# A change to a kernel

A Trainium2 kernel in Tile. Each change is traced through the code before it is run; then its result is given, and at the end why.

## The inputs

From the reference program:

~~~python
D_MODEL = 1024
BATCH = 1
SEQ = 1024
DEPTH = 1
CHUNK = 64
EPS = 1e-6
D_MIX = D_MODEL
CONV_K = 4
SSD_HEADS = 8
SSD_HEAD_DIM = 64
SSD_DIM = SSD_HEADS * SSD_HEAD_DIM
SSD_GROUPS = 2
SSD_STATE = 128
SSD_CONV_DIM = SSD_DIM + 2 * SSD_GROUPS * SSD_STATE
ATT_HEADS = 4
ATT_KV_HEADS = 2
ATT_HEAD_DIM = 64
ATT_DIM = ATT_HEADS * ATT_HEAD_DIM
ATT_KV_DIM = ATT_KV_HEADS * ATT_HEAD_DIM
WINDOW = 128
WIN_CHUNKS = WINDOW // CHUNK
GDN_HEADS = 4
GDN_HEAD_K = 64
GDN_HEAD_V = 64
GDN_KDIM = GDN_HEADS * GDN_HEAD_K
GDN_DIM = GDN_HEADS * GDN_HEAD_V
GDN_CONV_DIM = 2 * GDN_KDIM + GDN_DIM
FF = ((8 * D_MODEL // 3 + 255) // 256) * 256
IN_SIZES = (ATT_DIM, ATT_KV_DIM, ATT_KV_DIM,
            SSD_DIM, SSD_CONV_DIM, SSD_HEADS,
            GDN_CONV_DIM, GDN_DIM, GDN_HEADS, GDN_HEADS)
IN_COLS = sum(IN_SIZES)
kernel_name = "hybrid_ssd_swa_gdn_sandwich_block"
_drawn_inputs = setup_inputs
def setup_inputs(seed: int = 0) -> dict:
    key = jax.random.key(seed)
    ks = jax.random.split(key, 24)
    L = DEPTH
    def nrm(k, shape, scale):
        return jax.random.normal(k, shape, jnp.float32) * scale
    def gain(k, shape):
        return 1.0 + 0.05 * jax.random.normal(k, shape, jnp.float32)
    def dt_bias_init(k, shape):
        u = jax.random.uniform(k, shape, jnp.float32, math.log(1e-3), math.log(1e-1))
        dtv = jnp.exp(u)
        return dtv + jnp.log(-jnp.expm1(-dtv))
    def a_log_init(k, shape):
        return jnp.log(jax.random.uniform(k, shape, jnp.float32, 1.0, 16.0))
    return {
        "x": nrm(ks[0], (BATCH, SEQ, D_MODEL), 1.0),
        "pre_mix_norm": gain(ks[1], (L, D_MODEL)),
        "post_mix_norm": gain(ks[2], (L, D_MODEL)),
        "pre_ffn_norm": gain(ks[3], (L, D_MODEL)),
        "post_ffn_norm": gain(ks[4], (L, D_MODEL)),
        "w_in": nrm(ks[5], (L, D_MODEL, IN_COLS), D_MODEL ** -0.5),
        "w_out": nrm(ks[6], (L, D_MIX, D_MODEL), D_MIX ** -0.5),
        "attn_sinks": nrm(ks[7], (L, ATT_HEADS), 0.5),
        "ssd_conv_w": nrm(ks[8], (L, CONV_K, SSD_CONV_DIM), CONV_K ** -0.5),
        "ssd_conv_b": nrm(ks[9], (L, SSD_CONV_DIM), 0.01),
        "ssd_dt_bias": dt_bias_init(ks[10], (L, SSD_HEADS)),
        "ssd_A_log": a_log_init(ks[11], (L, SSD_HEADS)),
        "ssd_D": 1.0 + 0.1 * jax.random.normal(ks[12], (L, SSD_HEADS), jnp.float32),
        "ssd_norm_w": gain(ks[13], (L, SSD_DIM)),
        "gdn_conv_w": nrm(ks[14], (L, CONV_K, GDN_CONV_DIM), CONV_K ** -0.5),
        "gdn_dt_bias": dt_bias_init(ks[15], (L, GDN_HEADS)),
        "gdn_A_log": a_log_init(ks[16], (L, GDN_HEADS)),
        "gdn_norm_w": gain(ks[17], (L, GDN_HEAD_V)),
        "ffn_w_gate": nrm(ks[18], (L, D_MODEL, FF), D_MODEL ** -0.5),
        "ffn_w_up": nrm(ks[19], (L, D_MODEL, FF), D_MODEL ** -0.5),
        "ffn_w_down": nrm(ks[20], (L, FF, D_MODEL), FF ** -0.5),
    }
def setup_inputs(seed=0):
    import zlib
    import numpy as np
    out = dict(_drawn_inputs(seed))
    spreads = {}
    factors = {'attn_sinks': 64.0,
     'ssd_conv_b': 5.464,
     'gdn_dt_bias': 34.68,
     'gdn_norm_w': 3.663,
     'gdn_A_log': 8.0}
    for name, (base, spread) in spreads.items():
        noise = np.random.default_rng([zlib.crc32(name.encode()), seed]).standard_normal(out[name].shape)
        drawn = base * np.exp(spread * noise) if base else spread * noise
        out[name] = __import__('jax').numpy.asarray(drawn.astype(out[name].dtype))
    for name, factor in factors.items():
        out[name] = (out[name] * factor).astype(out[name].dtype)
    return out
~~~

## The kernel

This version passes the check below. Parts that the changes do not touch are left out, as marked.

~~~python
import math
from contextlib import ExitStack
import numpy as np
import concourse.bass as bass
import concourse.tile as tile
from concourse import mybir
F32 = mybir.dt.float32
F32R = mybir.dt.float32r
AF = mybir.ActivationFunctionType
ALU = mybir.AluOpType
PSUM = bass.MemoryType.PSUM
DRAM = bass.MemoryType.DRAM
AX = mybir.AxisListType.X
P = 128
SEQ = 1024
D = 1024
KB = D // P
HT = 512
NT = HT // P
FF = 2816
NF = FF // P
EPS = 1e-6
NEG = -1e30
CHUNKS = (5, 5, 4, 4, 4)
GT = 4
ACTS = 20
KQS = 3
SUBS = 2
SB = 2
EARLY = 2
CG = P // (GT * 16)
CW = 32 // CG
O_AQ, O_AK, O_AV, O_Z, O_X, O_DT, O_G, O_GZ, O_GB, O_GA = (
    0, 256, 384, 512, 1024, 2048, 2056, 2824, 3080, 3084)
INS = ["x", "pre_mix_norm", "post_mix_norm", "pre_ffn_norm", "post_ffn_norm", "w_in", "w_out",
# ... lines 36 to 38 left out
def shape_constants():
    i = np.arange(P)
    ident = np.eye(P, dtype=np.float32)
    upper = (i[:, None] <= i[None, :]).astype(np.float32)
    mask = np.where(i[:, None] <= i[None, :], 0.0, NEG).astype(np.float32)
    ones = np.ones((P, P), np.float32)
    sel = np.zeros((P, 12), np.float32)
    for h in range(12):
        sel[h, h] = sel[12 + h, h] = 1.0
    key = np.arange(2 * P) - P
    dist = np.abs(i[:, None] - key[None, :]).astype(np.float32)
    qc = i[:, None] // 64
    kc = key[None, :] // 64
    ok = (kc <= qc) & (kc >= qc - 2)
    tab = np.where(ok, -dist, NEG)
    return np.concatenate([ident, upper, ones, tab, mask, sel], axis=1).astype(np.float32)
def trunk(ctx, tc, a):
    nc = tc.nc
    dma = nc.sync.dma_start
    act = nc.scalar.activation
    vec, pool, pe = nc.vector, nc.gpsimd, nc.tensor
    stt = vec.scalar_tensor_tensor
    def f32(ap):
        return ap.bitcast(F32)
    perm = ctx.enter_context(tc.tile_pool(name="perm", bufs=1))
    wpool = ctx.enter_context(tc.tile_pool(name="wpool", bufs=3))
    hpool = ctx.enter_context(tc.tile_pool(name="hpool", bufs=1))
    npool = ctx.enter_context(tc.tile_pool(name="npool", bufs=4))
    small = ctx.enter_context(tc.tile_pool(name="small", bufs=3))
    dpool = ctx.enter_context(tc.tile_pool(name="dpool", bufs=1, space=DRAM))
    ps_mm = ctx.enter_context(tc.tile_pool(name="ps_mm", bufs=2, space=PSUM))
    ph1 = ExitStack()
    ps_gd = ph1.enter_context(tc.tile_pool(name="ps_gd", bufs=2, space=PSUM))
    ps_sd = ph1.enter_context(tc.tile_pool(name="ps_sd", bufs=2, space=PSUM))
    ps_at = ph1.enter_context(tc.tile_pool(name="ps_at", bufs=2, space=PSUM))
    banks = {"mm": ps_mm, "gd": ps_gd, "sd": ps_sd, "at": ps_at}
    jpool = [None, None]
    phase, cnt = [1], [0]
    def mx(name, stream="mm"):
        return banks[stream].tile([P, 512], F32, tag=stream, name=name)
    cst = perm.tile([P, 640], F32, name="cst")
    dma(cst[:, 0:128], a["consts"][:, 0:128])
    ident, upper, ones, neg_dist = cst[:, 0:128], cst[:, 128:256], cst[:, 256:384], cst[:, 384:640]
    mhalf = perm.tile([P, 8], F32, name="mhalf")
    pool.memset(mhalf, -0.5)
    ident_r = perm.tile([P, P], F32R, name="ident_r")
    mask_r = perm.tile([P, P], F32R, name="mask_r")
    sel_r = perm.tile([24, 12], F32R, name="sel_r")
    ncol = perm.tile([P, 24], F32, name="ncol")
    wconv = perm.tile([P, 14, 5], F32, name="wconv")
    row12 = perm.tile([P, 2, 12], F32, name="row12")
    dskip = perm.tile([P, 8], F32, name="dskip")
    sinks = perm.tile([P, 4], F32, name="sinks")
    arow = perm.tile([P, 12], F32, name="arow")
    def load_columns():
        nw = cpool.tile([P, HT + 3], F32, tag="cb", name="nw_in")
        pool.memset(nw[0:24, 0:P], 1.0)
        dma(nw[0:8, 0:P], a["pre_mix_norm"][0].rearrange("(k p) -> k p", p=P))
        dma(nw[8:16, 0:P], a["pre_ffn_norm"][0].rearrange("(k p) -> k p", p=P))
        dma(nw[18:22, 0:P], a["ssd_norm_w"][0].rearrange("(k p) -> k p", p=P))
        for i in range(4):
            dma(nw[22 + i // 2:23 + i // 2, (i % 2) * 64:(i % 2 + 1) * 64], a["gdn_norm_w"])
        pt = mx("pt_ncol", "gd")
        pe.transpose(pt[:, 0:24], nw[0:24, 0:P], ident[0:24, 0:24])
        vec.tensor_copy(ncol[:, 0:22], pt[:, 0:22])
        vec.tensor_scalar(ncol[:, 22:24], pt[:, 22:24], 0.5, None, op0=ALU.mult)
    def load_rest():
        dma(cst[:, 128:], a["consts"][:, 128:640])
        tmp = cpool.tile([P, HT + 3], F32, tag="cb", name="ctmp")
        dma(tmp[:, 0:140], a["consts"][:, 640:780])
        act(out=ident_r, in_=ident, func=AF.Copy)
        act(out=mask_r, in_=tmp[:, 0:128], func=AF.Copy)
        act(out=sel_r, in_=tmp[0:24, 128:140], func=AF.Copy)
        dma(row12[:, 0, 0:8], a["ssd_dt_bias"].to_broadcast([P, 8]))
        dma(row12[:, 0, 8:12], a["gdn_dt_bias"].to_broadcast([P, 4]))
        dma(row12[:, 1, 0:8], a["ssd_A_log"].to_broadcast([P, 8]))
        dma(row12[:, 1, 8:12], a["gdn_A_log"].to_broadcast([P, 4]))
        dma(dskip, a["ssd_D"].to_broadcast([P, 8]))
        dma(sinks, a["attn_sinks"].to_broadcast([P, 4]))
        act(out=arow, in_=row12[:, 1, :], func=AF.Exp)
        pt = mx("pt_conv", "gd")
        for nm, b0, c0 in (("gdn", 8, 0), ("gdn", 11, 384), ("ssd", 0, 0), ("ssd", 4, 512)):
            n = 3 if nm == "gdn" else 4
            cw = cpool.tile([P, HT + 3], F32, tag="cb", name=f"cw_{nm}{c0}")
            if nm == "gdn":
                pool.memset(cw[0:5, 0:n * P], 0.0)
            dma(cw[0:4, 0:n * P], a[f"{nm}_conv_w"][0][:, c0:c0 + n * P])
            if nm == "ssd":
                dma(cw[4:5, 0:n * P], a["ssd_conv_b"][:, c0:c0 + n * P])
            for b in range(n):
                c = 5 * (b0 + b)
                pe.transpose(pt[:, c:c + 5], cw[0:5, b * P:(b + 1) * P], ident[0:5, 0:5])
        act(out=wconv.rearrange("p b k -> p (b k)"), in_=pt[:, 0:70], func=AF.Copy, scale=0.5)
    def bc(ap, n):
        return ap[:, :, None].to_broadcast([ap.shape[0], ap.shape[1], n])
    def rsq(v, n, stream="mm"):
        r = small.tile([P, 8], F32, tag=f"rsq_{stream}", name="rsq")
        pool.tensor_tensor(r[:, 0:n], v, mhalf[:, 0:n], op=ALU.pow)
        return r[:, 0:n]
    def piece(name, parts, kb, zero_to=None):
        out = []
        with tc.high_priority():
            for k0 in range(0, kb, 4):
                n = min(4, kb - k0)
                raw = wpool.tile([P, 4, P], F32, tag="wr", name=f"wr_{name}{k0}")
                if zero_to is not None:
                    pool.memset(raw[:, :, zero_to:], 0.0)
                for lo, src in parts:
                    dma(raw[:, 0:n, lo:lo + src.shape[1]],
                        src[k0 * P:(k0 + n) * P].rearrange("(k p) c -> p k c", p=P))
                hi = wpool.tile([P, 4, P], F32R, tag="wh", name=f"wh_{name}{k0}")
                lo_ = wpool.tile([P, 4, P], F32R, tag="wl", name=f"wl_{name}{k0}")
                act(out=hi[:, 0:n], in_=raw[:, 0:n], func=AF.Copy)
                cnt[0] += 1
                eng = pool if phase[0] == 1 and cnt[0] % 2 else vec
                eng.tensor_tensor(lo_[:, 0:n], raw[:, 0:n], f32(hi[:, 0:n]), op=ALU.subtract)
                out += [(hi[:, k], lo_[:, k]) for k in range(n)]
        return out
    def gemm(ps, wp, hl):
        for k, ((whi, wlo), (hi, lo)) in enumerate(zip(wp, hl)):
            pe.matmul(ps, whi, hi, start=k == 0, stop=False)
            pe.matmul(ps, whi, lo, start=False, stop=False)
            pe.matmul(ps, wlo, hi, start=False, stop=k == len(wp) - 1)
    def split_alloc(name, hp):
        return [(hp.tile([P, HT], F32R, tag="hhi", name=f"hhi_{name}{k}", bufs=KB),
                 hp.tile([P, HT], F32R, tag="hlo", name=f"hlo_{name}{k}", bufs=KB))
                for k in range(KB)]
    def split_T(name, nats, t0, out, wcols, streams=("mm",)):
        n = len(nats)
        s = slice(t0 * P, (t0 + n) * P)
        for i, k0 in enumerate(range(0, KB, NT // n)):
            p = mx(f"tp_{name}{t0}{k0}", streams[i % len(streams)])
            for e in range(NT // n):
                for j in range(n):
                    c = (n * e + j) * P
                    pe.transpose(p[:, c:c + P], nats[j][:, (k0 + e) * P:(k0 + e + 1) * P], ident)
            for e in range(NT // n):
                k = k0 + e
                w = ncol[:, wcols + k:wcols + k + 1]
                q = p[:, n * e * P:n * (e + 1) * P]
                act(out=out[k][0][:, s], in_=q, func=AF.Copy, scale=w)
                stt(out=out[k][1][:, s], in0=q, scalar=w, in1=f32(out[k][0][:, s]),
                    op0=ALU.mult, op1=ALU.subtract)
    def rms_scale(t_nat):
        ss = small.tile([P, 2], F32, tag="ss", name="ss")
        for g in range(2):
            junk = jpool[0].tile([P, 512], mybir.dt.bfloat16, tag=jpool[1], name="junk", bufs=1)
            act(out=junk, in_=t_nat[:, g * 512:(g + 1) * 512], func=AF.Square,
                accum_out=ss[:, g:g + 1])
        return mean_rsq(ss, "mm")
    def mean_rsq(ss, name):
        v = small.tile([P, 1], F32, tag="ssv", name="ssv")
        vec.tensor_tensor(v, ss[:, 0:1], ss[:, 1:2], op=ALU.add)
        vec.tensor_scalar(v, v, 1.0 / D, EPS, op0=ALU.mult, op1=ALU.add)
        return rsq(v, 1)
    w_in = a["w_in"][0]
    x_in = a["x"][0]
    mixd = [dpool.tile([P, D], F32, name=f"mixd{t}") for t in range(2 * NT)]
    x1d = [dpool.tile([P, D], F32, name=f"x1d{t}") for t in range(2 * NT)]
    apool = ph1.enter_context(tc.tile_pool(name="apool", bufs=ACTS))
    kqpool = ph1.enter_context(tc.tile_pool(name="kqpool", bufs=KQS))
    hsm = ph1.enter_context(tc.tile_pool(name="hsm", bufs=2))
    cpool = ph1.enter_context(tc.tile_pool(name="cpool", bufs=2))
    mpool = ph1.enter_context(tc.tile_pool(name="mpool", bufs=1))
    stp = ph1.enter_context(tc.tile_pool(name="stp", bufs=1))
    jpool[:] = [cpool, "junk"]
    carry = stp.tile([P, 14, 3], F32, name="carry")
    S_bd = stp.tile([P, 2, P], F32, name="S_bd")
    pool.memset(S_bd, 0.0)
    ssd_st = stp.tile([P, 8, 64], F32, name="ssd_st")
    def load_norm(h):
        hT = None
        xts = []
        with tc.high_priority():
            for t in range(NT):
                xt = npool.tile([P, D], F32, tag="nat", name=f"x_{h}{t}")
                r0 = h * HT + t * P
                dma(xt, x_in[r0:r0 + P])
                xts.append(xt)
        step = 2 if h == 0 else NT
        for t0 in range(0, NT, step):
            nats = []
            for xt in xts[t0:t0 + step]:
                r = rms_scale(xt)
                vec.tensor_scalar(xt, xt, r, None, op0=ALU.mult)
                nats.append(xt)
            if t0 == 0:
                if h == 0:
                    load_columns()
                hT = split_alloc(f"a{h}", hpool)
            split_T(f"a{h}", nats, t0, hT, 0, ("gd", "sd", "at", "mm") if h == 0 else ("mm",))
        return hT
    def proj(h, hT, name, parts, zero_to=None):
        wp = piece(f"{name}{h}", parts, KB, zero_to)
        ps = ps_mm.tile([P, HT], F32, tag="mm", name=f"mm_{name}{h}")
        gemm(ps, wp, hT)
        return ps
    def conv_block(h, hT, name, col, b, out):
        ps = proj(h, hT, name, [(0, w_in[:, col:col + P])])
        cb = cpool.tile([P, HT + 3], F32, tag="cb", name=f"cb_{name}{h}")
        if h == 0:
            pool.memset(cb[:, 0:3], 0.0)
        else:
            pool.tensor_copy(cb[:, 0:3], carry[:, b, :])
        act(out=cb[:, 3:], in_=ps, func=AF.Copy)
        if h == 0:
            pool.tensor_copy(carry[:, b, :], cb[:, HT:HT + 3])
        u = out
        act(out=u, in_=ps, func=AF.Identity, scale=wconv[:, b, 3:4], bias=wconv[:, b, 4:5])
# ... lines 248 to 252 left out
        stt(out=out, in0=th, scalar=1.0, in1=u, op0=ALU.add, op1=ALU.mult)
    def gate_block(h, hT, name, col, out):
        ps = proj(h, hT, name, [(0, w_in[:, col:col + P])])
        th = cpool.tile([P, HT + 3], F32, tag="cb", name=f"gth_{name}{h}")[:, 0:HT]
        act(out=th, in_=ps, func=AF.Tanh, scale=0.5)
        stt(out=out, in0=th, scalar=1.0, in1=ps, op0=ALU.add, op1=ALU.mult)
    def ablk(name):
        return apool.tile([P, HT], F32, tag="act", name=name)
    def decay_block(h, hT):
        ps = proj(h, hT, "dt", [(0, w_in[:, O_DT:O_DT + 8]), (8, w_in[:, O_GA:O_GA + 4]),
                                (12, w_in[:, O_GB:O_GB + 4])], zero_to=16)
        dT = cpool.tile([P, HT + 3], F32, tag="cb", name=f"dT{h}")[0:16, 0:HT]
# ... lines 265 to 269 left out
        def sm(name, c=12, dt=F32):
            return hsm.tile([P, NT, c], dt, tag=name, name=f"{name}{h}")
        def tmp(name):
            return hsm.tile([P, NT, 12], F32, tag=name, name=f"{name}{h}", bufs=1)
# ... lines 274 to 277 left out
        vec.tensor_scalar(beta, beta, 1.0, 0.5, op0=ALU.add, op1=ALU.mult)
        ay = tmp("ay")
        stt(out=ay, in0=y, scalar=-1.0, in1=y, op0=ALU.mult, op1=ALU.max)
# ... lines 281 to 283 left out
        vec.tensor_scalar(d, e, 2.0, None, op0=ALU.add)
        vec.reciprocal(d, d)
        s = tmp("s")
        vec.tensor_tensor(s, e, d, op=ALU.mult)
        z = tmp("z")
        vec.tensor_tensor(z, s, s, op=ALU.mult)
# ... lines 290 to 293 left out
        stt(out=q, in0=q, scalar=1.0, in1=s, op0=ALU.add, op1=ALU.mult)
        vec.tensor_scalar(y, y, 0.0, None, op0=ALU.max)
        sp = sm("sp")
        stt(out=sp, in0=q, scalar=2.0, in1=y, op0=ALU.mult, op1=ALU.add)
        da = tmp("da")
        stt(out=da, in0=sp, scalar=-1.0, in1=arow[:, None, :].to_broadcast([P, NT, 12]),
            op0=ALU.mult, op1=ALU.mult)
# ... lines 301 to 306 left out
        cs = tmp("cs")
# ... lines 308 to 312 left out
        vec.tensor_tensor(dec, tot3, cs, op=ALU.subtract)
# ... lines 314 to 316 left out
        chl = hsm.tile([P, NT, 24], F32R, tag="chl", name=f"chl{h}", bufs=1)
# ... lines 318 to 322 left out
        csT = hsm.tile([24, HT], F32R, tag="csT", name=f"csT{h}")
# ... lines 324 to 338 left out
    def gdn_pre(h, t, sc, kq):
        n = f"{h}{t}"
        E = mpool.tile([P, 4, P], F32, tag="gE", name=f"gE{n}")
        decay_mats(sc, t, 8, 4, E, f"g{n}")
        tsl = slice(t * P, (t + 1) * P)
# ... lines 344 to 348 left out
        kn = mpool.tile([P, 256], F32, tag="kn", name=f"kn{n}", bufs=GT)
        act(out=kn, in_=pk[:, 0:256], func=AF.Copy)
        sq = mpool.tile([P, HT], F32, tag="sq", name=f"sq{n}").rearrange("p (a b) -> p a b", a=8)
        act(out=sq.rearrange("p a b -> p (a b)"), in_=pk, func=AF.Square)
        def s4(tag, c=4):
            return mpool.tile([P, c], F32, tag=tag, name=f"{tag}{n}", bufs=GT + 1)
        ssq = s4("ssq", 8)
        vec.tensor_reduce(ssq, sq, axis=AX, op=ALU.add)
        vec.tensor_scalar(ssq, ssq, EPS, None, op0=ALU.add)
# ... lines 358 to 365 left out
        Wn = mpool.tile([P, 4, P], F32, tag="Wn", name=f"Wn{n}", bufs=GT)
        QK = mpool.tile([P, 4, P], F32, tag="QK", name=f"QK{n}", bufs=GT)
# ... lines 368 to 372 left out
        for e in range(2):
            for b in range(2):
                hh = 2 * b + e
                stt(out=Wn[:, hh, :], in0=g4[e][:, b, 0], scalar=nbR2[:, hh:hh + 1],
                    in1=E[:, hh, :], op0=ALU.mult, op1=ALU.mult)
            vec.tensor_tensor(QK[:, e::2, :], g4[e][:, :, 1], E[:, e::2, :], op=ALU.mult)
        return dict(n=n, kn=kn, rq=rq, rinv=rinv, bR2=bR2, bR2d=bR2d, Wn=Wn, QK=QK, kq=kq,
                    tsl=tsl, t=t, h=h, sc=sc)
    def gdn_diag(grp, name):
        cd = dpool.tile([GT, 4, 4, 32, 32], F32, tag="cd", name=f"cd{name}", bufs=2)
        for i, g in enumerate(grp):
            for b in range(4):
                s = slice(b * 32, (b + 1) * 32)
                dma(cd[i, :, b].rearrange("h j i -> j h i"), g["Wn"][s, :, s])
        W = mpool.tile([P, D], F32, tag="Wst", name=f"Wst{name}").rearrange("p (j i) -> p j i", j=32)
        src = cd.rearrange("t h b j i -> (t h b) (j i)")
        for c in range(CG):
            dma(W[c::CG].rearrange("p j i -> p (j i)"), src)
        pool.memset(W.rearrange("p j i -> p (j i)")[:, 0:1024:33], 1.0)
        T = mpool.tile([P, CW, 32], F32, tag="Tst", name=f"Tst{name}")
        dma(T, a["tinit"].rearrange("p (c j) -> p c j", c=CW))
        pr = mpool.tile([P, HT], F32, tag="sq", name=f"Tpr{name}").rearrange("p (c j) -> p c j", c=CW)
        cuts = [slice(c, c + CW // SUBS) for c in range(0, CW, CW // SUBS)]
        for i in range(1, 32):
            for c in cuts:
                vec.tensor_tensor(pr[:, c, 0:i + 1], T[:, c, 0:i + 1],
                                  W[:, None, 0:i + 1, i].to_broadcast([P, CW // SUBS, i + 1]),
                                  op=ALU.mult)
            for c in cuts:
                vec.tensor_reduce(T[:, c, i], pr[:, c, 0:i + 1], axis=AX, op=ALU.add)
        vd = dpool.tile([GT, 4, P, 32], F32, tag="vd", name=f"vd{name}", bufs=2)
        dma(vd.rearrange("t h (q c) j -> (t h q) (c j)", c=CW), T.rearrange("p c j -> p (c j)"))
        return vd
    def gdn_inv(g, vd, i):
        n = g["n"]
        Wn = g["Wn"]
        Vd = mpool.tile([P, 4, 32], F32, tag="Vd", name=f"Vd{n}")
        dma(Vd, vd[i].rearrange("h p j -> p h j"))
        V = mpool.tile([P, 4, P], F32, tag="V", name=f"V{n}")
        pool.memset(V, 0.0)
        T64 = mpool.tile([64, 4, 64], F32, tag="T64", name=f"T64{n}")
        pool.memset(T64, 0.0)
        T2 = mpool.tile([P, 4, 32], F32, tag="T2", name=f"T2{n}")
        for b in range(4):
            s = slice(b * 32, (b + 1) * 32)
            pool.tensor_copy(V[s, :, s], Vd[s])
        vec.transpose(T2, Vd)
        pool.tensor_copy(T64[0:32, :, 0:32], T2[0:32])
        pool.tensor_copy(T64[32:64, :, 32:64], T2[32:64])
        p1 = mx(f"lx{n}", "gd")
        x1 = p1[:, 0:128].rearrange("p (h c) -> p h c", h=4)
        X = mpool.tile([P, 4, 32], F32, tag="X32", name=f"X32{n}")
        for A in (0, 64):
            B = A + 32
# ... lines 427 to 432 left out
        for A in (0, 64):
            B = A + 32
# ... lines 435 to 444 left out
        X6 = mpool.tile([P, 4, 64], F32, tag="X64", name=f"X64{n}")
# ... lines 446 to 451 left out
    def gdn_scan(g, vT, gzT):
        n, t, tsl, sc, kq = g["n"], g["t"], g["tsl"], g["sc"], g["kq"]
        first = g["h"] == 0 and t == 0
        egc = bc(sc["ecs"][:, t, 8:12], 64)
        def t256(tag):
            return mpool.tile([P, 4, 64], F32, tag=tag, name=f"{tag}{n}")
# ... lines 458 to 507 left out
        s4 = small.tile([P, 4], F32, tag="gs4", name=f"gs4{n}")
        vec.tensor_reduce(s4, sq, axis=AX, op=ALU.add)
        rq2 = small.tile([P, 4], F32, tag="grq2", name=f"grq2{n}")
        pool.tensor_tensor(rq2, g["rq"], g["rq"], op=ALU.mult)
        vec.tensor_tensor(s4, s4, rq2, op=ALU.mult)
        vec.tensor_scalar(s4, s4, 1.0 / 64.0, EPS, op0=ALU.mult, op1=ALU.add)
        r = rsq(s4, 4, "gd")
        cm = small.tile([P, 4], F32, tag="gcm", name=f"gcm{n}")
        pool.tensor_tensor(cm, r, g["rq"], op=ALU.mult)
        vec.tensor_tensor(oo, oo, bc(cm, 64), op=ALU.mult)
        pool.tensor_tensor(oo, oo, gz, op=ALU.mult)
        dma(mixd[g["h"] * NT + t][:, 768:1024], oo.rearrange("p h d -> p (h d)"))
    def ssd_tile(h, t, g, sc, xT, BT, CT, zT):
        n = f"{h}{t}{g}"
        first, last = h == 0 and t == 0, h == 1 and t == NT - 1
        tsl = slice(t * P, (t + 1) * P)
        hs = slice(4 * g, 4 * g + 4)
        def s256(tag, bufs=SB):
            return mpool.tile([P, 4, 64], F32, tag=tag, name=f"{tag}{n}", bufs=bufs)
        def v4(ap):
            return ap.rearrange("p (h d) -> p h d", h=4)
        E = mpool.tile([P, 4, P], F32, tag="sE", name=f"sE{n}", bufs=2)
# ... lines 530 to 537 left out
        bn = mpool.tile([P, P], F32, tag="bn", name=f"bn{n}", bufs=SB)
# ... lines 539 to 568 left out
        vec.tensor_tensor(y, yd, xd, op=ALU.add)
        vec.tensor_tensor(y, y, zn, op=ALU.mult)
        ss = small.tile([P, 1], F32, tag="sss", name=f"sss{n}")
# ... lines 572 to 574 left out
        vec.tensor_scalar(y, y, r, None, op0=ALU.mult)
        dma(mixd[h * NT + t][:, 256 + g * 256:512 + g * 256], y.rearrange("p h d -> p (h d)"))
    def att_tile(h, t, kv, aq, ak, av, prev):
        n = f"{h}{t}{kv}"
        first = h == 0 and t == 0
        tsl = slice(t * P, (t + 1) * P)
        k0 = P if first else 0
        rows = slice(kv * 64, (kv + 1) * 64)
        hs = slice(2 * kv, 2 * kv + 2)
        def s2(tag):
            return small.tile([P, 2], F32, tag=tag, name=f"{tag}{n}", bufs=2)
        sc_ = mpool.tile([P, 2, 2 * P], F32, tag="asc", name=f"asc{n}", bufs=2)
# ... lines 587 to 600 left out
        m, nm, es, sm = s2("am"), s2("anm"), s2("aes"), s2("asm")
        vec.tensor_reduce(m, sc_[:, :, k0:], axis=AX, op=ALU.max)
        stt(out=m, in0=m, scalar=0.125, in1=sinks[:, hs], op0=ALU.mult, op1=ALU.max)
# ... lines 604 to 609 left out
        vec.tensor_tensor(sm, sm, es, op=ALU.add)
        vec.reciprocal(sm, sm)
        pT = mpool.tile([P, 2, 2, P], F32, tag="apT", name=f"apT{n}")
        kts = [1] if first else [0, 1]
        pp = mx(f"tp_p{n}", "at").rearrange("p (k e l) -> p k e l", k=2, e=2)
# ... lines 615 to 629 left out
        o = mpool.tile([P, 2, 64], F32, tag="aout", name=f"aout{n}", bufs=1)
# ... lines 631 to 634 left out
    def half(h, hT, before_att):
        sc = decay_block(h, hT)
        kq = [kqpool.tile([P, 2, HT], F32, tag="kq", name=f"kq{h}{b}") for b in range(2)]
        for b in range(2):
            conv_block(h, hT, f"gk{b}", O_G + 256 + b * P, 10 + b, kq[b][:, 0])
            conv_block(h, hT, f"gq{b}", O_G + b * P, 8 + b, kq[b][:, 1])
        vT, gzT = [], []
        grp = [gdn_pre(h, t, sc, kq) for t in range(NT)]
        vd = gdn_diag(grp, f"{h}")
        for b in range(2):
            vT.append(ablk(f"gv{h}{b}"))
            conv_block(h, hT, f"gv{b}", O_G + 512 + b * P, 12 + b, vT[b])
        for b in range(2):
            gzT.append(ablk(f"gz{h}{b}"))
            gate_block(h, hT, f"gz{b}", O_GZ + b * P, gzT[b])
        for t in range(NT):
            gdn_inv(grp[t], vd, t)
            gdn_scan(grp[t], vT, gzT)
        for g in range(2):
            blk = {}
            for nm, b in (("B", 4 + g), ("C", 6 + g), ("x0", 2 * g), ("x1", 2 * g + 1)):
                blk[nm] = ablk(f"{nm}{h}{g}")
                conv_block(h, hT, f"{nm}{g}", O_X + b * P, b, blk[nm])
            for b in range(2):
                blk[f"z{b}"] = ablk(f"z{b}{h}{g}")
                gate_block(h, hT, f"z{b}{g}", O_Z + (2 * g + b) * P, blk[f"z{b}"])
            for t in range(NT):
                ssd_tile(h, t, g, sc, (blk["x0"], blk["x1"]), blk["B"], blk["C"],
                         (blk["z0"], blk["z1"]))
        aq = []
        for b in range(2):
            ps = proj(h, hT, f"aq{b}", [(0, w_in[:, b * 64:b * 64 + 64]),
                                        (64, w_in[:, 128 + b * 64:192 + b * 64])])
            aq.append(ablk(f"aq{h}{b}"))
            act(out=aq[b], in_=ps, func=AF.Copy)
        ps = proj(h, hT, "ak", [(0, cols(O_AK))])
        ak = ablk(f"ak{h}")
        act(out=ak, in_=ps, func=AF.Copy)
        ps = proj(h, hT, "av", [(0, cols(O_AV))])
        avT = cpool.tile([P, HT + 3], F32, tag="cb", name=f"avT{h}")[:, 0:HT]
        act(out=avT, in_=ps, func=AF.Copy)
        p = mx(f"tp_av{h}")
        for t in range(NT):
            pe.transpose(p[:, t * P:(t + 1) * P], avT[:, t * P:(t + 1) * P], ident)
        av = ablk(f"av{h}").rearrange("p (t c) -> p t c", t=NT)
        act(out=av, in_=p.rearrange("p (t c) -> p t c", t=NT), func=AF.Copy)
        nxt = before_att()
        for t in range(NT):
            for kv in range(2):
                att_tile(h, t, kv, aq, ak, av, att_prev[0])
        att_prev[0] = (ak, av)
        return nxt
    def post(name, h, t, outT, wrow, res_src, sink, tpool, tag, streams):
        tsl = slice(t * P, (t + 1) * P)
        r0 = h * NT + t
        pp, ss2 = [], small.tile([P, 2], F32, tag="ss2", name=f"ss2{name}{t}")
        for g in range(2):
            p = mx(f"tp_o{name}{t}{g}", streams[(2 * t + g) % len(streams)])
            for c in range(4):
                pe.transpose(p[:, c * P:(c + 1) * P], outT[4 * g + c][:, tsl], ident)
            junk = jpool[0].tile([P, 512], mybir.dt.bfloat16, tag=jpool[1], name="junko", bufs=1)
            act(out=junk, in_=p, func=AF.Square, accum_out=ss2[:, g:g + 1])
            pp.append(p)
        r = mean_rsq(ss2, name)
        xt = npool.tile([P, D], F32, tag="nat", name=f"res{name}{t}")
        dma(xt, res_src(r0))
        for g in range(2):
            s = slice(g * 512, (g + 1) * 512)
            tm = tpool.tile([P, 512], F32, tag=tag, name=f"otm{name}{t}{g}", bufs=2)
            stt(out=tm, in0=pp[g], scalar=r, in1=wrow[g], op0=ALU.mult, op1=ALU.mult)
            vec.tensor_tensor(xt[:, s], xt[:, s], tm, op=ALU.add)
        dma(sink(r0), xt)
        return xt
    def out_proj(h, mpool_, opool, tag, obufs, streams):
        mT = split_alloc(f"m{h}", mpool_)
        nats = []
        for t in range(NT):
            mt = npool.tile([P, D], F32, tag="nat", name=f"mixn{h}{t}")
            dma(mt, mixd[h * NT + t])
            nats.append(mt)
        split_T(f"m{h}", nats, 0, mT, 16, streams)
        outT = []
        for b in range(8):
            wp = piece(f"wo{h}{b}", [(0, a["w_out"][0][:, b * P:(b + 1) * P])], KB)
            ps = ps_mm.tile([P, HT], F32, tag="mm", name=f"mm_o{h}{b}")
            gemm(ps, wp, mT)
            o = opool.tile([P, HT], F32, tag=tag, name=f"oT{h}{b}", bufs=obufs)
            act(out=o, in_=ps, func=AF.Copy)
            outT.append(o)
        row = []
        for g in range(2):
            r = opool.tile([P, HT], F32, tag=tag, name=f"pm_row{h}{g}", bufs=obufs)
            dma(r, a["post_mix_norm"][:, g * HT:(g + 1) * HT].to_broadcast([P, HT]))
            row.append(r)
        return outT, row
    def ffn_in(h, x1_tile, hp, streams):
        hT = split_alloc(f"f{h}", hp)
        x1 = []
        for t in range(NT):
            xt = x1_tile(t)
            r = rms_scale(xt)
            vec.tensor_scalar(xt, xt, r, None, op0=ALU.mult)
            x1.append(xt)
        split_T(f"f{h}", x1, 0, hT, 8, streams)
        return hT
    def x_rows(r):
        return x_in[r * P:(r + 1) * P]
    hT = load_norm(0)
    load_rest()
    hT = half(0, hT, lambda: load_norm(1))
    half(1, hT, lambda: None)
    outT0, row0 = out_proj(0, hpool, apool, "act", ACTS, ("mm",))
    h2 = [ffn_in(0, lambda t: post("o0", 0, t, outT0, row0, x_rows, lambda r: x1d[r], cpool, "cb",
                                   ("sd",)), hpool, ("mm",))]
    ph1.close()
    phase[0] = 2
    ph2 = ctx.enter_context(tc.tile_pool(name="ph2", bufs=1, reuse_waits="tile"))
    banks["tp"] = ctx.enter_context(tc.tile_pool(name="ps_tp", bufs=2, space=PSUM, reuse_waits="tile"))
    banks["f"] = ctx.enter_context(tc.tile_pool(name="ps_f", bufs=4, space=PSUM, reuse_waits="tile"))
    jpool[:] = [ph2, "junk"]
    wg, wu, wd = a["ffn_w_gate"][0], a["ffn_w_up"][0], a["ffn_w_down"][0]
    def gate_up(f, hs):
        c = slice(f * P, (f + 1) * P)
        n = f"{f}_{hs[0]}"
        gp = piece(f"g{n}", [(0, wg[:, c])], KB)
        up = piece(f"u{n}", [(0, wu[:, c])], KB)
        for h in hs:
            pg = mx(f"fg{f}{h}", "f")
            gemm(pg, gp, h2[h])
            pu = mx(f"fu{f}{h}", "f")
            gemm(pu, up, h2[h])
            sg = ph2.tile([P, HT], F32, tag="sg", name=f"sg{f}{h}", bufs=2)
            act(out=sg, in_=pg, func=AF.Silu)
            vec.tensor_tensor(sg, sg, pu, op=ALU.mult)
            hi = ph2.tile([P, HT], F32R, tag="fhi", name=f"fhi{f}{h}", bufs=2 * max(CHUNKS))
            lo = ph2.tile([P, HT], F32R, tag="flo", name=f"flo{f}{h}", bufs=2 * max(CHUNKS))
            act(out=hi, in_=sg, func=AF.Copy)
            vec.tensor_tensor(lo, sg, f32(hi), op=ALU.subtract)
            fT[h].append((hi, lo))
    def down(ci, f0, nf, b, hs):
        dp = piece(f"d{ci}{b}_{hs[0]}", [(0, wd[f0 * P:(f0 + nf) * P, b * P:(b + 1) * P])], nf)
        for h in hs:
            ps = mx(f"mm_d{ci}{b}{h}")
            gemm(ps, dp, fT[h])
            if ci == 0:
                act(out=acc[h][b], in_=ps, func=AF.Copy)
            else:
                vec.tensor_tensor(acc[h][b], acc[h][b], ps, op=ALU.add)
    fT = [[], []]
    for f in range(0, EARLY):
        gate_up(f, (0,))
    outT1, row1 = out_proj(1, ph2, ph2, "oT", 10, ("tp",))
    h2.append(ffn_in(1, lambda t: post("o1", 1, t, outT1, row1, x_rows, lambda r: x1d[r], ph2, "otm",
                                       ("tp",)), ph2, ("tp",)))
    pf_row = []
    for g in range(2):
        r = ph2.tile([P, HT], F32, tag=f"pf{g}", name=f"pf_row{g}")
        dma(r, a["post_ffn_norm"][:, g * HT:(g + 1) * HT].to_broadcast([P, HT]))
        pf_row.append(r)
    acc = [[ph2.tile([P, HT], F32, tag=f"acc{h}{b}" if h == 0 else "oT", name=f"acc{h}{b}",
                     bufs=1 if h == 0 else 10) for b in range(8)] for h in range(2)]
    for f in range(EARLY, CHUNKS[0]):
        gate_up(f, (0,))
    for f in range(CHUNKS[0]):
        gate_up(f, (1,))
    f0 = 0
    for ci, nf in enumerate(CHUNKS):
        if ci > 0:
            fT = [[], []]
            for f in range(f0, f0 + nf):
                gate_up(f, (0, 1))
        last = ci == len(CHUNKS) - 1
        for hs in ((0,), (1,)) if last else ((0, 1),):
            for b in range(8):
                down(ci, f0, nf, b, hs)
        f0 += nf
    out = a["out"][0]
    for h in range(2):
        for t in range(NT):
            post(f"f{h}", h, t, acc[h], pf_row, lambda r: x1d[r],
                 lambda r: out[r * P:(r + 1) * P], ph2, "otm", ("tp", "tp", "f", "f"))
def kernel(**inputs):
    import concourse.bacc as bacc
    from concourse.bass_utils import run_bass_kernel_spmd
    nc = bacc.Bacc("TRN2", target_bir_lowering=False, num_devices=1)
    arrays, args = {}, {}
    def add(name, arr):
        arr = np.ascontiguousarray(arr)
        arrays[f"in_{name}_dram"] = arr
        args[name] = nc.dram_tensor(f"in_{name}_dram", arr.shape, mybir.dt.from_np(arr.dtype),
                                    kind="ExternalInput").ap()
    for name in INS:
        add(name, inputs[name])
    add("consts", shape_constants())
    tinit = np.zeros((P, CW, 32), np.float32)
    for p in range(P):
        for c in range(CW):
            tinit[p, c, (p % CG) * CW + c] = 1.0
    add("tinit", tinit.reshape(P, CW * 32))
    args["out"] = nc.dram_tensor("out_0_dram", (1, SEQ, D), F32, kind="ExternalOutput").ap()
    with tile.TileContext(nc, schedule_with_timeline_sim=True) as tc:
        with ExitStack() as ctx:
            trunk(ctx, tc, args)
    r = run_bass_kernel_spmd(nc, [arrays], core_ids=[0])
    return r.results[0]["out_0_dram"]
~~~

## The check

Each version is built for the chip and then run in the instruction-level simulator with its race detector on. The run must end, and the outputs must be finite and agree with the reference within bounds. A version can fail by a data race, a semaphore race, a deadlock, NaN or inf, wrong values, a read of memory that it has not written, or a refusal by the build. The simulator fills memory that was never written with NaN and refuses most reads of bytes that still belong to an earlier tile. Tile gives a tile its slot at its first write; tiles of one tag take their slots in the order in which the code first writes them, while other ready work may be reordered; a deadlock over slots is found when the kernel is built. The race detector takes semaphore waits and drains, with what follows from them, as order. Queue order serves between TensorE's matmuls and transposes, except in the row-tile case below; on another engine it does not order a compute instruction's write after an earlier compute instruction's read, whatever the distance. It also counts as data races, when nothing orders them, two engines on one PSUM bank and 32-partition quadrant, reads included; two matmuls from different row tiles of one tiling mode into one bank and quadrant; and two Pool instructions in which different Q7 cores both read or both write the same 16 partitions, the cores being counted from each operand's start partition. A wait on an engine's compute instruction covers its earlier compute instructions. Most reads of SBUF or PSUM bytes last written under another tensor's name are refused, padding included.

## Change 1, to the kernel above

~~~diff
--- before.py
+++ after.py
@@ -21,13 +21,13 @@
 NF = FF // P
 EPS = 1e-6
 NEG = -1e30
-CHUNKS = (5, 5, 4, 4, 4)
+CHUNKS = (4, 4, 4, 3, 3, 4)
 GT = 4
 ACTS = 20
 KQS = 3
-SUBS = 2
 SB = 2
 EARLY = 2
+WS = 9
 CG = P // (GT * 16)
 CW = 32 // CG
 O_AQ, O_AK, O_AV, O_Z, O_X, O_DT, O_G, O_GZ, O_GB, O_GA = (
@@ -62,6 +62,7 @@
         return ap.bitcast(F32)
     perm = ctx.enter_context(tc.tile_pool(name="perm", bufs=1))
     wpool = ctx.enter_context(tc.tile_pool(name="wpool", bufs=3))
+    wsp = [None]
     hpool = ctx.enter_context(tc.tile_pool(name="hpool", bufs=1))
     npool = ctx.enter_context(tc.tile_pool(name="npool", bufs=4))
     small = ctx.enter_context(tc.tile_pool(name="small", bufs=3))
@@ -146,14 +147,26 @@
                 for lo, src in parts:
                     dma(raw[:, 0:n, lo:lo + src.shape[1]],
                         src[k0 * P:(k0 + n) * P].rearrange("(k p) c -> p k c", p=P))
-                hi = wpool.tile([P, 4, P], F32R, tag="wh", name=f"wh_{name}{k0}")
-                lo_ = wpool.tile([P, 4, P], F32R, tag="wl", name=f"wl_{name}{k0}")
+                hi = wsp[0].tile([P, 4, P], F32R, tag="wh", name=f"wh_{name}{k0}")
+                lo_ = wsp[0].tile([P, 4, P], F32R, tag="wl", name=f"wl_{name}{k0}")
                 act(out=hi[:, 0:n], in_=raw[:, 0:n], func=AF.Copy)
                 cnt[0] += 1
                 eng = pool if phase[0] == 1 and cnt[0] % 2 else vec
                 eng.tensor_tensor(lo_[:, 0:n], raw[:, 0:n], f32(hi[:, 0:n]), op=ALU.subtract)
                 out += [(hi[:, k], lo_[:, k]) for k in range(n)]
         return out
+    def row_piece(name, src, hi, lo):
+        with tc.high_priority():
+            raw = wpool.tile([P, 4, P], F32, tag="wr", name=f"wr_{name}").rearrange("p a b -> p (a b)")
+            dma(raw, src)
+            act(out=hi, in_=raw, func=AF.Copy)
+            vec.tensor_tensor(lo, raw, f32(hi), op=ALU.subtract)
+        return hi, lo
+    def gemm_rows(ps, hl, wp, tsl):
+        for k, ((hi, lo), (whi, wlo)) in enumerate(zip(hl, wp)):
+            pe.matmul(ps, hi[:, tsl], whi, start=k == 0, stop=False)
+            pe.matmul(ps, hi[:, tsl], wlo, start=False, stop=False)
+            pe.matmul(ps, lo[:, tsl], whi, start=False, stop=k == len(wp) - 1)
     def gemm(ps, wp, hl):
         for k, ((whi, wlo), (hi, lo)) in enumerate(zip(wp, hl)):
             pe.matmul(ps, whi, hi, start=k == 0, stop=False)
@@ -171,7 +184,7 @@
             for e in range(NT // n):
                 for j in range(n):
                     c = (n * e + j) * P
-                    pe.transpose(p[:, c:c + P], nats[j][:, (k0 + e) * P:(k0 + e + 1) * P], ident)
+                    pe.transpose(p[:, c:c + P], nats[j](k0 + e), ident)
             for e in range(NT // n):
                 k = k0 + e
                 w = ncol[:, wcols + k:wcols + k + 1]
@@ -179,6 +192,10 @@
                 act(out=out[k][0][:, s], in_=q, func=AF.Copy, scale=w)
                 stt(out=out[k][1][:, s], in0=q, scalar=w, in1=f32(out[k][0][:, s]),
                     op0=ALU.mult, op1=ALU.subtract)
+    def cols_of(xt):
+        return lambda k: xt[:, k * P:(k + 1) * P]
+    def halves_of(o):
+        return lambda k: o[k // 4][:, k % 4 * P:(k % 4 + 1) * P]
     def rms_scale(t_nat):
         ss = small.tile([P, 2], F32, tag="ss", name="ss")
         for g in range(2):
@@ -195,6 +212,7 @@
     x_in = a["x"][0]
     mixd = [dpool.tile([P, D], F32, name=f"mixd{t}") for t in range(2 * NT)]
     x1d = [dpool.tile([P, D], F32, name=f"x1d{t}") for t in range(2 * NT)]
+    wsp[0] = ph1.enter_context(tc.tile_pool(name="wsp1", bufs=3))
     apool = ph1.enter_context(tc.tile_pool(name="apool", bufs=ACTS))
     kqpool = ph1.enter_context(tc.tile_pool(name="kqpool", bufs=KQS))
     hsm = ph1.enter_context(tc.tile_pool(name="hsm", bufs=2))
@@ -221,7 +239,7 @@
             for xt in xts[t0:t0 + step]:
                 r = rms_scale(xt)
                 vec.tensor_scalar(xt, xt, r, None, op0=ALU.mult)
-                nats.append(xt)
+                nats.append(cols_of(xt))
             if t0 == 0:
                 if h == 0:
                     load_columns()
@@ -392,14 +410,10 @@
         T = mpool.tile([P, CW, 32], F32, tag="Tst", name=f"Tst{name}")
         dma(T, a["tinit"].rearrange("p (c j) -> p c j", c=CW))
         pr = mpool.tile([P, HT], F32, tag="sq", name=f"Tpr{name}").rearrange("p (c j) -> p c j", c=CW)
-        cuts = [slice(c, c + CW // SUBS) for c in range(0, CW, CW // SUBS)]
         for i in range(1, 32):
-            for c in cuts:
-                vec.tensor_tensor(pr[:, c, 0:i + 1], T[:, c, 0:i + 1],
-                                  W[:, None, 0:i + 1, i].to_broadcast([P, CW // SUBS, i + 1]),
-                                  op=ALU.mult)
-            for c in cuts:
-                vec.tensor_reduce(T[:, c, i], pr[:, c, 0:i + 1], axis=AX, op=ALU.add)
+            vec.tensor_tensor(pr[:, :, 0:i + 1], T[:, :, 0:i + 1],
+                              W[:, None, 0:i + 1, i].to_broadcast([P, CW, i + 1]), op=ALU.mult)
+            vec.tensor_reduce(T[:, :, i], pr[:, :, 0:i + 1], axis=AX, op=ALU.add)
         vd = dpool.tile([GT, 4, P, 32], F32, tag="vd", name=f"vd{name}", bufs=2)
         dma(vd.rearrange("t h (q c) j -> (t h q) (c j)", c=CW), T.rearrange("p c j -> p (c j)"))
         return vd
@@ -684,74 +698,68 @@
                 att_tile(h, t, kv, aq, ak, av, att_prev[0])
         att_prev[0] = (ak, av)
         return nxt
-    def post(name, h, t, outT, wrow, res_src, sink, tpool, tag, streams):
-        tsl = slice(t * P, (t + 1) * P)
-        r0 = h * NT + t
-        pp, ss2 = [], small.tile([P, 2], F32, tag="ss2", name=f"ss2{name}{t}")
+    def block(name, h, mT, hT, wtile, otile, rows, pair, tstream):
+        step = 2 if pair else NT
+        for t0 in range(0, NT, step):
+            nats = []
+            for t in range(t0, t0 + step):
+                mt = npool.tile([P, D], F32, tag="nat", name=f"mixn{h}{t}")
+                dma(mt, mixd[h * NT + t])
+                nats.append(cols_of(mt))
+            split_T(f"m{h}", nats, t0, mT, 16, (tstream,))
+        o = [[None, None] for _ in range(NT)]
+        ss = [small.tile([P, 2], F32, tag="oss", name=f"oss{h}{t}", bufs=NT) for t in range(NT)]
         for g in range(2):
-            p = mx(f"tp_o{name}{t}{g}", streams[(2 * t + g) % len(streams)])
-            for c in range(4):
-                pe.transpose(p[:, c * P:(c + 1) * P], outT[4 * g + c][:, tsl], ident)
-            junk = jpool[0].tile([P, 512], mybir.dt.bfloat16, tag=jpool[1], name="junko", bufs=1)
-            act(out=junk, in_=p, func=AF.Square, accum_out=ss2[:, g:g + 1])
-            pp.append(p)
-        r = mean_rsq(ss2, name)
-        xt = npool.tile([P, D], F32, tag="nat", name=f"res{name}{t}")
-        dma(xt, res_src(r0))
+            cs = slice(g * HT, (g + 1) * HT)
+            wp = [row_piece(f"wo{h}{g}{k}", a["w_out"][0][k * P:(k + 1) * P, cs],
+                            wtile(f"woh{h}{g}{k}"), wtile(f"wol{h}{g}{k}")) for k in range(KB)]
+            for t in range(NT):
+                r0 = h * NT + t
+                if g == 1:
+                    xt = npool.tile([P, D], F32, tag="nat", name=f"res{h}{t}")
+                    dma(xt, x_in[r0 * P:(r0 + 1) * P])
+                ps = ps_mm.tile([P, HT], F32, tag="mm", name=f"mm_o{h}{g}{t}")
+                gemm_rows(ps, mT, wp, slice(t * P, (t + 1) * P))
+                o[t][g] = otile(f"o{h}{g}{t}", t, g)
+                act(out=o[t][g], in_=ps, func=AF.Copy)
+                junk = jpool[0].tile([P, 512], mybir.dt.bfloat16, tag=jpool[1], name="junko", bufs=1)
+                act(out=junk, in_=ps, func=AF.Square, accum_out=ss[t][:, g:g + 1])
+                if g == 0:
+                    continue
+                r = mean_rsq(ss[t], name)
+                for e in range(2):
+                    s = slice(e * 512, (e + 1) * 512)
+                    stt(out=o[t][e], in0=o[t][e], scalar=r, in1=rows[e], op0=ALU.mult, op1=ALU.mult)
+                    vec.tensor_tensor(xt[:, s], xt[:, s], o[t][e], op=ALU.add)
+                dma(x1d[r0], xt)
+                r = rms_scale(xt)
+                for e in range(2):
+                    vec.tensor_scalar(o[t][e], xt[:, e * 512:(e + 1) * 512], r, None, op0=ALU.mult)
+                if t % 2:
+                    split_T(f"f{h}", [halves_of(o[t - 1]), halves_of(o[t])], t - 1, hT, 8, (tstream,))
+        return hT
+    def norm_rows(src, tiles):
         for g in range(2):
-            s = slice(g * 512, (g + 1) * 512)
-            tm = tpool.tile([P, 512], F32, tag=tag, name=f"otm{name}{t}{g}", bufs=2)
-            stt(out=tm, in0=pp[g], scalar=r, in1=wrow[g], op0=ALU.mult, op1=ALU.mult)
-            vec.tensor_tensor(xt[:, s], xt[:, s], tm, op=ALU.add)
-        dma(sink(r0), xt)
-        return xt
-    def out_proj(h, mpool_, opool, tag, obufs, streams):
-        mT = split_alloc(f"m{h}", mpool_)
-        nats = []
-        for t in range(NT):
-            mt = npool.tile([P, D], F32, tag="nat", name=f"mixn{h}{t}")
-            dma(mt, mixd[h * NT + t])
-            nats.append(mt)
-        split_T(f"m{h}", nats, 0, mT, 16, streams)
-        outT = []
-        for b in range(8):
-            wp = piece(f"wo{h}{b}", [(0, a["w_out"][0][:, b * P:(b + 1) * P])], KB)
-            ps = ps_mm.tile([P, HT], F32, tag="mm", name=f"mm_o{h}{b}")
-            gemm(ps, wp, mT)
-            o = opool.tile([P, HT], F32, tag=tag, name=f"oT{h}{b}", bufs=obufs)
-            act(out=o, in_=ps, func=AF.Copy)
-            outT.append(o)
-        row = []
-        for g in range(2):
-            r = opool.tile([P, HT], F32, tag=tag, name=f"pm_row{h}{g}", bufs=obufs)
-            dma(r, a["post_mix_norm"][:, g * HT:(g + 1) * HT].to_broadcast([P, HT]))
-            row.append(r)
-        return outT, row
-    def ffn_in(h, x1_tile, hp, streams):
-        hT = split_alloc(f"f{h}", hp)
-        x1 = []
-        for t in range(NT):
-            xt = x1_tile(t)
-            r = rms_scale(xt)
-            vec.tensor_scalar(xt, xt, r, None, op0=ALU.mult)
-            x1.append(xt)
-        split_T(f"f{h}", x1, 0, hT, 8, streams)
-        return hT
-    def x_rows(r):
-        return x_in[r * P:(r + 1) * P]
+            dma(tiles[g], src[:, g * HT:(g + 1) * HT].to_broadcast([P, HT]))
+        return tiles
     hT = load_norm(0)
     load_rest()
     hT = half(0, hT, lambda: load_norm(1))
     half(1, hT, lambda: None)
-    outT0, row0 = out_proj(0, hpool, apool, "act", ACTS, ("mm",))
-    h2 = [ffn_in(0, lambda t: post("o0", 0, t, outT0, row0, x_rows, lambda r: x1d[r], cpool, "cb",
-                                   ("sd",)), hpool, ("mm",))]
+    rows = norm_rows(a["post_mix_norm"], [cpool.tile([P, HT + 3], F32, tag="cb", name=f"pm_row0{g}")[:, 0:HT]
+                                          for g in range(2)])
+    mT = split_alloc("m0", hpool)
+    h2 = [block("o0", 0, mT, mT, lambda nm: apool.tile([P, HT], F32R, tag="act", name=nm),
+                lambda nm, t, g: (ablk(nm) if g == 0 else
+                                  kqpool.tile([P, 2, HT], F32, tag="kq", name=nm)[:, 0]), rows, False, "mm")]
     ph1.close()
     phase[0] = 2
     ph2 = ctx.enter_context(tc.tile_pool(name="ph2", bufs=1, reuse_waits="tile"))
     banks["tp"] = ctx.enter_context(tc.tile_pool(name="ps_tp", bufs=2, space=PSUM, reuse_waits="tile"))
     banks["f"] = ctx.enter_context(tc.tile_pool(name="ps_f", bufs=4, space=PSUM, reuse_waits="tile"))
     jpool[:] = [ph2, "junk"]
+    wsp[0] = ctx.enter_context(tc.tile_pool(name="wsp2", bufs=WS, reuse_waits="tile"))
+    ftile = lambda nm, tag, dt=F32R: ph2.tile([P, HT], dt, tag=tag, name=nm, bufs=2 * max(CHUNKS))
     wg, wu, wd = a["ffn_w_gate"][0], a["ffn_w_up"][0], a["ffn_w_down"][0]
     def gate_up(f, hs):
         c = slice(f * P, (f + 1) * P)
@@ -766,33 +774,55 @@
             sg = ph2.tile([P, HT], F32, tag="sg", name=f"sg{f}{h}", bufs=2)
             act(out=sg, in_=pg, func=AF.Silu)
             vec.tensor_tensor(sg, sg, pu, op=ALU.mult)
-            hi = ph2.tile([P, HT], F32R, tag="fhi", name=f"fhi{f}{h}", bufs=2 * max(CHUNKS))
-            lo = ph2.tile([P, HT], F32R, tag="flo", name=f"flo{f}{h}", bufs=2 * max(CHUNKS))
+            hi, lo = ftile(f"fhi{f}{h}", "fhi"), ftile(f"flo{f}{h}", "flo")
             act(out=hi, in_=sg, func=AF.Copy)
             vec.tensor_tensor(lo, sg, f32(hi), op=ALU.subtract)
             fT[h].append((hi, lo))
-    def down(ci, f0, nf, b, hs):
-        dp = piece(f"d{ci}{b}_{hs[0]}", [(0, wd[f0 * P:(f0 + nf) * P, b * P:(b + 1) * P])], nf)
-        for h in hs:
-            ps = mx(f"mm_d{ci}{b}{h}")
-            gemm(ps, dp, fT[h])
+    def down(ci, f0, nf, order):
+        wp = {}
+        for g, t in order:
+            if g not in wp:
+                cs = slice(g * HT, (g + 1) * HT)
+                wp[g] = [row_piece(f"d{ci}{g}{f}", wd[f * P:(f + 1) * P, cs],
+                                   *[wsp[0].tile([P, 4, P], F32R, tag=tg, name=f"{tg}_d{ci}{g}{f}")
+                                     .rearrange("p a b -> p (a b)") for tg in ("wh", "wl")])
+                         for f in range(f0, f0 + nf)]
+            h, j = t // NT, t % NT
+            ps = mx(f"mm_d{ci}{g}{t}", "f")
+            gemm_rows(ps, fT[h], wp[g], slice(j * P, (j + 1) * P))
             if ci == 0:
-                act(out=acc[h][b], in_=ps, func=AF.Copy)
+                act(out=acc[t][g], in_=ps, func=AF.Copy)
             else:
-                vec.tensor_tensor(acc[h][b], acc[h][b], ps, op=ALU.add)
+                vec.tensor_tensor(acc[t][g], acc[t][g], ps, op=ALU.add)
+            if ci == len(CHUNKS) - 1 and g == 1:
+                finish(t)
+    out = a["out"][0]
+    def finish(t):
+        xt = npool.tile([P, D], F32, tag="nat", name=f"resf{t}")
+        dma(xt, x1d[t])
+        ss = small.tile([P, 2], F32, tag="oss", name=f"fss{t}", bufs=NT)
+        for g in range(2):
+            junk = jpool[0].tile([P, 512], mybir.dt.bfloat16, tag=jpool[1], name="junkf", bufs=1)
+            act(out=junk, in_=acc[t][g], func=AF.Square, accum_out=ss[:, g:g + 1])
+        r = mean_rsq(ss, f"f{t}")
+        for g in range(2):
+            s = slice(g * 512, (g + 1) * 512)
+            stt(out=acc[t][g], in0=acc[t][g], scalar=r, in1=pf_row[g], op0=ALU.mult, op1=ALU.mult)
+            eng = vec if g == 0 or t == 2 * NT - 1 else pool
+            eng.tensor_tensor(xt[:, s], xt[:, s], acc[t][g], op=ALU.add)
+        dma(out[t * P:(t + 1) * P], xt)
     fT = [[], []]
     for f in range(0, EARLY):
         gate_up(f, (0,))
-    outT1, row1 = out_proj(1, ph2, ph2, "oT", 10, ("tp",))
-    h2.append(ffn_in(1, lambda t: post("o1", 1, t, outT1, row1, x_rows, lambda r: x1d[r], ph2, "otm",
-                                       ("tp",)), ph2, ("tp",)))
-    pf_row = []
-    for g in range(2):
-        r = ph2.tile([P, HT], F32, tag=f"pf{g}", name=f"pf_row{g}")
-        dma(r, a["post_ffn_norm"][:, g * HT:(g + 1) * HT].to_broadcast([P, HT]))
-        pf_row.append(r)
-    acc = [[ph2.tile([P, HT], F32, tag=f"acc{h}{b}" if h == 0 else "oT", name=f"acc{h}{b}",
-                     bufs=1 if h == 0 else 10) for b in range(8)] for h in range(2)]
+    rows = norm_rows(a["post_mix_norm"], [ph2.tile([P, HT], F32, tag=f"pf{g}", name=f"pm_row1{g}")
+                                          for g in range(2)])
+    mT = split_alloc("m1", ph2)
+    h2.append(block("o1", 1, mT, mT, lambda nm: ph2.tile([P, HT], F32R, tag="acc", name=nm, bufs=16),
+                    lambda nm, t, g: ftile(nm, ("fhi", "flo")[g], F32), rows, True, "tp"))
+    pf_row = norm_rows(a["post_ffn_norm"], [ph2.tile([P, HT], F32, tag=f"pf{g}", name=f"pf_row{g}")
+                                            for g in range(2)])
+    acc = [[ph2.tile([P, HT], F32, tag="acc", name=f"acc{t}{g}", bufs=16) for g in range(2)]
+           for t in range(2 * NT)]
     for f in range(EARLY, CHUNKS[0]):
         gate_up(f, (0,))
     for f in range(CHUNKS[0]):
@@ -803,16 +833,12 @@
             fT = [[], []]
             for f in range(f0, f0 + nf):
                 gate_up(f, (0, 1))
-        last = ci == len(CHUNKS) - 1
-        for hs in ((0,), (1,)) if last else ((0, 1),):
-            for b in range(8):
-                down(ci, f0, nf, b, hs)
+        if ci == len(CHUNKS) - 1:
+            order = [(g, t) for t in range(2 * NT) for g in range(2)]
+        else:
+            order = [(g, t) for g in range(2) for t in range(2 * NT)]
+        down(ci, f0, nf, order)
         f0 += nf
-    out = a["out"][0]
-    for h in range(2):
-        for t in range(NT):
-            post(f"f{h}", h, t, acc[h], pf_row, lambda r: x1d[r],
-                 lambda r: out[r * P:(r + 1) * P], ph2, "otm", ("tp", "tp", "f", "f"))
 def kernel(**inputs):
     import concourse.bacc as bacc
     from concourse.bass_utils import run_bass_kernel_spmd
~~~

### Trace

1. The hunks in order.
- Constants: `CHUNKS` becomes six entries, `SUBS` goes, `WS = 9` comes.
- `piece` takes `wh`/`wl` from `wsp[0]`; `row_piece` and `gemm_rows` are new.
- `split_T` calls `nats[j](k0 + e)`; `cols_of` and `halves_of` supply the callables.
- `wsp1` (3 bufs) opens in `ph1`; `load_norm` appends `cols_of(xt)`.
- `gdn_diag` drops the two-way cut.
- `post`, `out_proj` and `ffn_in` give way to `block` and `norm_rows`, using tags `act`, `kq`, `cb`, `nat`, `oss`, `mm`.
- Phase 2: `wsp2`, `ftile`, a row-oriented `down`, `finish`, `acc` as 16 slots of one tag, `pf0`/`pf1` shared by two row pairs, and a new `order`.

2. Chunks: 4+4+4+3+3+4 = 22 = `NF`. In `down`, `wp[g]` lists f0..f0+nf-1 and `fT[h]` holds the same f values in the same order. Chunk 0 fills `fT[0]` with f=0,1 early and 2,3 later, and `fT[1]` with 0..3. The zip pairs match, and `len(wp)` equals nf, so `stop` falls on the last product.

3. `wsp[0]` starts as None. `piece` is first called through `proj` in `half(0, ...)`, after `wsp1` is entered. After `ph1.close()`, `wsp2` is set before `gate_up(0, (0,))`. `row_piece` in block 0 uses `wpool` for raw and `apool` for hi/lo. No call meets None.

4. `gdn_diag`, i=1: `pr[:, :, 0:2]` is [128,16,2] and W broadcasts from [128,1,2] to [128,16,2] with CW=16. i=31 reaches 32 columns. The reduce writes `T[:, :, i]`, [128,16]. The old halves were independent slices of c, so the arithmetic is unchanged. Each reduce reads what the multiply just wrote on VectorE; the Trainium skill's VectorE page says such a read needs a semaphore, and Tile generates one from the tracked overlap.

5. `gemm_rows` orientation: stationary `hi[:, tsl]` is [128 features, 128 tokens], moving `whi` is [128 features, 512 columns], so ps is [128 tokens, 512], one 2 KiB bank. The three hi/lo products accumulate with start only at k=0. Both operands are F32R tiles written as F32R. For w_out, rows k*128.. match feature block k of mT.

6. `split_T` with n=4: eight banks, e=0, c=j*128. With n=2, t0=2: k0=0,2,4,6, c=(2e+j)*128, s=256:512, q is 256 wide. `halves_of` at k=5 gives `o[1][:, 128:256]`, feature 640 onward. Correct. `o[t - 1]` is captured as the list object, both entries filled by then.

7. `block(..., mT, mT, ...)`: does writing the FFN input destroy operands still needed? g=0 for all t reads mT first. In g=1, t=0 reads columns 0:128, t=1 reads 128:256, then the split writes 0:256. t=2,3 read 256:512, then 256:512 is written. Every overwritten column has had its last GEMM read traced earlier, so Tile puts a WAR wait on the ACT and VectorE writes. Gains used are `ncol` 16.. then 8.., as before.

8. Slots of `act` (20) in block 0: 16 weight tiles for g=0, four `ablk` outputs, total 20. The g=1 weights need 16, and the g=0 weights are freed by the t=3 GEMM, which waits on nothing later. Tag `kq` (3): outputs t=0,1,2 take three; t=3 needs one freed by the split after t=1, earlier in the code. Tag `cb` (2): both row tiles, with no other `cb` user inside the block. `oss` (4): four live. `nat` (4): four mix tiles released by the first split, then one residual tile per t.

9. Slots in block 1: `acc` (16) holds 16 weights per g, reused for g=1 and then for the accumulators, whose first writes come after. `fhi` (8): two early tiles plus four outputs is 6, then f=2,3 make 8, then four for h=1. Would the ninth meet a slot still holding live `fT[0]`? The slots come from a free pool: the passing phase 1 keeps `ak0`/`av0` live while the second half takes its twenty `act` tiles, where a strict ring would block on them. The four outputs are released by the splits, so 8 live tiles fit. `flo` follows the same count. `pf0`/`pf1` pass from `pm_row1` to `pf_row` after the block's last stt.

10. Weight slots in `down`: ordinary chunks hold at most 4 per g. The last chunk alternates g, so 4+4 = 8 of 9 stay live, and no later piece exists. `gate_up` holds 4. `wr` (3) carries raws in code order, each released after its subtract. The `f` tag (4 banks) is taken in code order; banks are 2+2+4 = 8.

11. Space in phase 2, bytes per partition. perm about 4264; `wr` 6144; `hpool` 32768; `npool` 16384; `small` about 2048; `junk` 1024; `sg` 4096; `fhi`+`flo` 32768; `hhi`+`hlo` 32768; `acc` 32768; `pf` 4096; `wsp2` 9*2*2048 = 36864. Sum about 205992 against about 208 KiB: about 7000 left, with `small` estimated. Phase 1 moves `wh`/`wl` between pools and swaps `ss2` for `oss`, about 32 bytes.

12. Values in `block`: o is copied from ps, Square accumulates into `ss[t][:, g]`, and at g=1 both columns exist. x + o*r*row goes to `x1d[r0]`; the same xt feeds `rms_scale`; o is overwritten with the normalised rows. Each residual tile is fully loaded from `x_in`. All eight `x1d` tiles are written before `finish` reads them.

13. `finish(t)` runs at g=1 in the last chunk, where `order` puts (0,t) before (1,t), so both halves are complete. Chunk 0 writes each `acc[t][g]` by ACT before any add. The Pool add for g=1 touches only SBUF, partitions 0-127 from start 0, columns 512:1024, so each Q7 core keeps its own partitions; VectorE has 0:512. The store waits for both. VectorE instructions have at most one PSUM input.

14. Closures: `finish`, `pf_row`, `acc` and `out` are all bound before the first `down` call. `cols` and `att_prev` are not printed in either version, and no removed line defines them.

15. Nothing traced leads to a fault. The riskiest access is the in-place reuse of mT as FFN input, closed by `if t % 2:` placing each split after both column reads. Second is the `fhi` slot reuse, closed by the free pool; third is phase 2 space, with several KiB spare. Forecast: the version builds and agrees with the reference.

Verdict before the run: it passes the check (chance of passing: 87 in 100).

### Result

The version passed the check.

## Why change 1 passed

A near version deadlocked:

~~~text
DeadlockException: Deadlock detected!
Tile mixn10_6447 (needed by I-6448, InstDMACopy from kernel.py::707) is waiting for a slot of tag 'nat' of pool 'npool' (bufs=4); all of that tag's slots are held by res00_5959, res01_6012, res02_6101, res03_6154.
Tile o010_5986 (needed by I-5987, InstActivation from kernel.py::724) is waiting for a slot of tag 'act' of pool 'apool' (bufs=20); all of that tag's slots are held by o000_5820, o001_5849, o002_5878, o003_5907, woh010_5911, woh011_5917, woh012_5923, woh013_5929, woh014_5935, woh015_5941, woh016_5947, woh017_5953, wol010_5912, wol011_5918, wol012_5924, wol013_5930, wol014_5936, wol015_5942, wol016_5948, wol017_5954.
[cut]
~~~

From that version to this one:

~~~diff
--- before.py
+++ after.py
@@ -751,5 +751,6 @@
     mT = split_alloc("m0", hpool)
     h2 = [block("o0", 0, mT, mT, lambda nm: apool.tile([P, HT], F32R, tag="act", name=nm),
-                lambda nm, t, g: ablk(nm), rows, False, "mm")]
+                lambda nm, t, g: (ablk(nm) if g == 0 else
+                                  kqpool.tile([P, 2, HT], F32, tag="kq", name=nm)[:, 0]), rows, False, "mm")]
     ph1.close()
     phase[0] = 2
~~~

The tightest place is tag `act` of `apool`, with `ACTS = 20` slots. During g=0, `block` takes 16 weight tiles and four outputs from `ablk(nm)`, filling all 20. For g=1 the 16 new weight tiles take the slots of the old ones, and the four g=0 outputs stay live until the splits. No `act` slot is left for a g=1 output.

The line `kqpool.tile([P, 2, HT], F32, tag="kq", name=nm)[:, 0]` puts those outputs in the three `kq` slots. Outputs t=0, 1 and 2 fit; t=3 uses a slot released by the split after t=1.

The near version used `ablk(nm)` for both g. Its message shows `o010` waiting on `act`, held by `o000` to `o003`, `woh010` to `woh017` and `wol010` to `wol017`: 4+16 = 20. The g=0 outputs are released by the splits, which need `rms_scale(xt)` and so the sum that takes in `o010`. The g=1 weights are released by the t=3 GEMM, but without the copy into `o010` its `mm` bank is not released. With two such banks the GEMMs likely stop after t=1. The `mixn10` wait on `nat` follows, since the four residual tiles cannot finish. The slot rule comes from the code's `bufs` and the message.

On a chip. No chip run of this version is shown, and a pass in the simulator leaves that open.

The trace in hindsight. The forecast was right. Step 8 decided it: 16+4 = 20 for `act`, then three `kq` slots with the fourth output waiting on the split after t=1. It did not spell out the cycle that arises if g=1 outputs share `act`, and step 15 ranked other accesses as riskier.

Step 11 has one slip: "perm about 4264". The printed tiles sum to 4232 bytes before padding; the margin of about 7000 bytes hardly moves.

Step 9's free-pool inference was sound: one half takes 20 `act` tiles while `ak0` and `av0` stay live. The pass settles its doubt about `fhi`, and the space estimate in step 11. Step 14 leaned on the unprinted `cols` and `att_prev`.

To carry over. When a loop keeps first-pass outputs live while second-pass weights reuse the same tag, count weights plus live outputs at the first second-pass output, and check that whatever would release a slot does not need that output.
